# A change to a kernel

A Trainium2 kernel in Tile. Each change is traced through the code before it is run; then its result is given, and at the end why.

## The inputs

From the reference program:

~~~python
D_MODEL = 1024
BATCH = 1
SEQ = 2048
DEPTH = 1
MEM_LEN = 256
RMS_EPS = 1e-6
RW_HEADS = 8
RW_HEAD_DIM = 64
RW_WIDTH = RW_HEADS * RW_HEAD_DIM
DECAY_LORA = 64
AAA_LORA = 64
LNX_EPS = 64e-5
L2_EPS = 1e-12
SW_HEADS = 8
SW_KV_HEADS = 2
SW_GROUP = SW_HEADS // SW_KV_HEADS
SW_HEAD_DIM = 64
SW_WIDTH = SW_HEADS * SW_HEAD_DIM
SW_KV_WIDTH = SW_KV_HEADS * SW_HEAD_DIM
WINDOW = 128
BLOCK = 128
ROPE_THETA = 10000.0
NEG_INF = -1e30
X_HEADS = 4
X_HEAD_DIM = 128
X_WIDTH = X_HEADS * X_HEAD_DIM
N_BRANCHES = 3
IN_SPLITS = (RW_WIDTH, RW_WIDTH, RW_WIDTH, DECAY_LORA, AAA_LORA, RW_WIDTH,
             SW_WIDTH, SW_KV_WIDTH, SW_KV_WIDTH, SW_WIDTH,
             X_WIDTH, X_WIDTH,
             N_BRANCHES * D_MODEL)
IN_WIDTH = sum(IN_SPLITS)
kernel_name = 'hybrid_rwkv7_swa_sink_memxattn_gated'
~~~

The reference program's inputs, by name, type and shape:

~~~text
x: float32 [1, 2048, 1024]
mem: float32 [1, 256, 1024]
positions: int32 [1, 2048]
norm_g: float32 [1, 1024]
mem_norm_g: float32 [1, 1024]
w_in: float32 [1, 1024, 7552]
mu_rkv: float32 [1, 3, 512]
mu_wa: float32 [1, 2, 64]
w0: float32 [1, 512]
w2: float32 [1, 64, 512]
a0: float32 [1, 512]
a2: float32 [1, 64, 512]
k_k: float32 [1, 512]
k_a: float32 [1, 512]
r_k: float32 [1, 8, 64]
lnx_g: float32 [1, 512]
lnx_b: float32 [1, 512]
q_norm_g: float32 [1, 64]
k_norm_g: float32 [1, 64]
sinks: float32 [1, 8]
xq_norm_g: float32 [1, 128]
xk_norm_g: float32 [1, 128]
w_mem_kv: float32 [1, 1024, 1024]
w_proj_a: float32 [1, 512, 1024]
w_proj_b: float32 [1, 512, 1024]
w_proj_c: float32 [1, 512, 1024]
w_out: float32 [1, 1024, 1024]
~~~

## The kernel

This version passes the check below. Parts that the changes do not touch are left out, as marked.

~~~python
import math
from contextlib import ExitStack
import numpy as np
import concourse.bass as bass
import concourse.tile as tile
from concourse import mybir
F32 = mybir.dt.float32
F32R = mybir.dt.float32r
BF16 = mybir.dt.bfloat16
I32 = mybir.dt.int32
AF = mybir.ActivationFunctionType
ALU = mybir.AluOpType
AX = mybir.AxisListType
PSUM = bass.MemoryType.PSUM
T, D, M = 2048, 1024, 256
# ... lines 16 to 21 stand in the diff
DEC = 0.5 * math.exp(-0.5)
B_R, B_K, B_V, B_WA, B_ZA, B_Q, B_SK, B_SV, B_ZB, B_XQ, B_ZC, B_G = 0, 4, 8, 12, 13, 17, 21, 22, 23, 27, 31, 35
PV = {}
_n = 0
for _name, _w in (("norm_g", 8), ("mem_norm_g", 8), ("mu_r", 4), ("mu_k", 4), ("mu_v", 4), ("mu_wa", 1),
                  ("w0", 4), ("a0", 4), ("k_k", 4), ("k_a", 4), ("r_k", 4), ("lnx_g", 4), ("lnx_b", 4),
                  ("q_g", 1), ("k_g", 1), ("xq_g", 1), ("xk_g", 1)):
    PV[_name] = (_n, _w)
    _n += _w
NPV = _n
LAT = {"PE": 200, "DVE": 45, "ACT": 35, "POOL": 80, "SP": 30}
NAMES = {mybir.EngineType.PE: "PE", mybir.EngineType.DVE: "DVE", mybir.EngineType.Activation: "ACT",
         mybir.EngineType.Pool: "POOL", mybir.EngineType.SP: "SP"}
class Step:
    def __init__(self, ins, masks):
        self.ins, self.eng = ins, NAMES[ins.engine]
# ... lines 38 to 44 stand in the diff
        return isinstance(self.ins, mybir.InstDMA)
    @staticmethod
    def region(ap, masks):
        t, dims = ap.tensor, tuple(tuple(d) for d in ap.ap)
        if not hasattr(t, "source_name"):
            return None
        if t._space != bass.MemoryType.SB:
            return t.name, 1, 1, dims, t._space == PSUM, ap.dtype
        row = math.prod(list(t.shape)[1:])
        key = dims, ap.offset, row
        if key not in masks:
            p, f = divmod(ap.offset, row)
            m = 1 << f
            for st, n in reversed(dims[1:]):
                if st:
                    m = sum(m << st * i for i in range(n)) if st * n < 4096 else -1
            masks[key] = sum(1 << q for q in range(p // 32, (p + dims[0][1] - 1) // 32 + 1)), m
        return (t.name, *masks[key], dims, False, ap.dtype)
    def n(self, r):
        return math.prod(d[1] for d in r[3][1:])
    def cost_PE(self):
        out, mov, w = self.writes[0], *self.reads[:2]
        n = self.n(out)
# ... lines 68 to 89 stand in the diff
        two = len(self.reads) > 1
        self.dur = (1300 if n > 256 else 900 if n > 64 else 450 + 150 * n) if two else 180 + 0.8 * n
        self.busy = self.dur + 80
    def cost_SP(self):
        self.dur, self.busy = 2200, 420
def steps(instructions, manual, ahead=1000):
    out, masks, seen, byname, opener = [], {}, {}, {}, {}
    for ins in instructions:
        if isinstance(ins, mybir.BassTilePoolBoundary):
            continue
        s = Step(ins, masks)
        for rs, w in ((s.reads, False), (s.writes, True)):
            for name, parts, words, _, psum, _ in rs:
                s.before |= {q for q, w2, p2, m2 in seen.get(name, ()) if (w or w2 or psum) and q is not s and p2 & parts and m2 & words}
        for name, parts, words, *_ in s.reads:
            seen.setdefault(name, []).append((s, False, parts, words))
        for name, parts, words, *_ in s.writes:
            old = seen.setdefault(name, [])
            old[:] = [x for x in old if x[0] is s or x[2] & ~parts or x[3] & ~words] + [(s, True, parts, words)]
        s.before |= {byname[x] for x in manual.get(ins.name, ())}
        s.before |= {opener.setdefault(r[0], s) for r in s.writes + s.reads} - {s}
        for b in s.before:
            b.after.append(s)
        byname[ins.name] = s
        s.rank = len(out)
        if any(r[0].startswith("whl") and (s.bytes or r[5] == F32R) for r in s.writes):
            s.rank = max(s.rank - ahead, min(s.rank, 15))
        if s.eng != "PE" and any(r[4] for r in s.reads):
            s.rank -= 600
        if s.eng == "DVE" and s.writes and s.writes[0][0].startswith(("ibc", "Yi")):
            s.rank += 500
        out.append(s)
    return out
class Tag:
    def __init__(self, bufs):
        self.free, self.queue = [None] * bufs, []
def lay_out(tc, todo):
    metas = {tag: meta.bufs for p in tc.info.pools if p.space != bass.MemoryType.DRAM for tag, meta in p.tag_meta.items()}
    source = {t.name: t.source_name for t in tc.info.tiles}
# ... lines 129 to 134 stand in the diff
            if source[r[0]] in tags and r[0] not in opened:
                opened.add(r[0])
                s.opens.append(r[0])
                tags[source[r[0]]].queue.append(r[0])
    left = {name: len(u) for name, u in users.items()}
    heads = {tag: 0 for tag in tags}
    clock = {e: 0.0 for e in NAMES.values()}
    ready, parked = {e: {} for e in clock}, set()
    orders = {e: [] for e in clock}
    missing = {s: len(s.before) for s in todo}
    def seen_by(s, b):
        if b.eng == s.eng:
# ... lines 147 to 153 stand in the diff
                return None
# ... lines 155 to 160 stand in the diff
        if at is None:
            parked.add(s)
            ready[s.eng].pop(s, None)
        else:
            parked.discard(s)
            ready[s.eng][s] = max([at] + [seen_by(s, b) for b in s.before])
    last = {name: {} for name in users}
    for s in todo:
        if not missing[s]:
            offer(s)
    tile, fp32, wires = (128, 128), False, 0
    for _ in todo:
        best = None
        for e, rs in ready.items():
            if rs:
                at = max(clock[e], min(rs.values()))
                if best is None or at < best[0]:
                    best = at, e
        at, e = best
# ... lines 180 to 186 stand in the diff
            if s.dense and fp32:
                clock[e] += 95
            elif s.tile != tile and s.tile[1] < 128:
                clock[e] += 49
            tile, fp32 = s.tile, not s.dense
        else:
            clock[e] = at + s.busy
        s.end = at + s.dur
        if s.bytes:
            wires = s.end = max(wires, s.end) + s.bytes / 330
        del ready[e][s]
        orders[e].append(s)
        again = set()
        for name in s.opens:
# ... lines 201 to 203 left out
            again.add(tag)
        for name in {r[0] for r in s.reads + s.writes}:
            if e not in last[name] or last[name][e].end < s.end:
                last[name][e] = s
            left[name] -= 1
            if not left[name] and source[name] in tags:
                tags[source[name]].free.append(name)
                again.add(source[name])
        for a in s.after:
            missing[a] -= 1
            if not missing[a]:
                offer(a)
        if again:
# ... lines 217 to 224 stand in the diff
            tc.add_manual_dep(b.ins, a.ins.name, how, reason="order")
def build(tc, A, nsb=4):
    nc = tc.nc
    es = ExitStack()
    V, S, G, PE = nc.vector, nc.scalar, nc.gpsimd, nc.tensor
    def pool(name, bufs, **kw):
# ... lines 231 to 237 stand in the diff
    gp_ = pool("gp", NG)
    bp = pool("bp", 1)
    cp = pool("cp", 1)
    xp = pool("xp", 1)
    def g2(dt=F32, shape=(128, TB)):
        return gp_.tile(list(shape), dt, name="g2")
    ps = pool("ps", 1, space=PSUM)
    def mm_ps():
        return ps.tile([128, 512], F32, name="mm", bufs=2)
    def rw_ps():
        return ps.tile([128, 512], F32, name="rw", bufs=2)
    def s_ps():
        return ps.tile([128, 512], F32, name="as_", bufs=2)
    def o_ps():
        return ps.tile([128, 512], F32, name="oo", bufs=1)
    manual = {}
    def behind(later, earlier, done=False):
        manual.setdefault(later.ins.name, []).append(earlier.ins.name)
        tc.add_manual_dep(later.ins, earlier.ins.name, mybir.DependencyInfo(
            mybir.DependencyClass.Sync if done else mybir.DependencyClass.NoSync, mybir.DependencyReason.DATA), reason="order")
    def const(name, shape, src=None):
        t = (bp if name == "ident" else fp if name == "eye32" else cp).tile(shape, F32, name="c_" + name)
        nc.sync.dma_start(t, A[name] if src is None else src)
# ... lines 261 to 266 left out
    ident = const("ident", [128, 128])
# ... lines 268 to 274 left out
                xt = g2() if h else rp.tile([128, TB], F32, name="rt", bufs=NRT)
# ... lines 276 to 278 left out
    bones = const("bones", [128, 2])
# ... lines 280 to 283 left out
    def pcol(name, i=0):
        o, w = PV[name]
        return pv[:, o + i:o + i + 1]
# ... lines 287 to 295 left out
    def dcol(name, i=0):
        return dv[:, DV[name][0] + i:DV[name][0] + i + 1]
# ... lines 298 to 309 left out
    def rpow(out, in_, add, scale=1.0):
# ... lines 311 to 316 left out
    dp = pool("dp", 1, space=bass.MemoryType.DRAM)
    kept = {}
    def wblock(src, key=None):
        w = wp.tile([128, 2, 512], F32R, name="whl")
        if key in kept:
            nc.sync.dma_start(w.bitcast(F32), kept[key])
            return w[:, 0], w[:, 1]
        raw = wp.tile([128, 512], F32, name="whl")
        nc.sync.dma_start(raw, src)
        S.activation(w[:, 0], raw, AF.Copy)
        V.tensor_tensor(w[:, 1], raw, w[:, 0].bitcast(F32), op=ALU.subtract)
        if key is not None and nsb > 1:
            kept[key] = dp.tile([128, 2, 512], F32, name=f"k{len(kept)}")
            nc.sync.dma_start(kept[key], w.bitcast(F32))
        return w[:, 0], w[:, 1]
    def wtiles(src, k, key=None):
        for b in range(2):
            hi, lo = (t.rearrange("p (k c) -> p k c", k=k // 2) for t in wblock(src[:, b * 512:(b + 1) * 512], key and key + (b,)))
# ... lines 335 to 342 left out
    def norm_T(src_rows, ntile, g, hi, lo, ahead=None):
# ... lines 344 to 352 left out
        for h in range(0, ntile, 2):
            xs = ahead[h // 2] if ahead else load(h)
            for i, xt in zip((h, h + 1), xs):
                for u in range(2):
                    sq = rp.tile([128, 512], BF16, name="ibc", bufs=2)
                    if ahead and u:
                        V.tensor_tensor_reduce(sq, xt[u], xt[u], 1.0, 0.0, ALU.mult, ALU.add, ss[:, i, u:u + 1])
                    else:
                        S.activation(sq, xt[u], AF.Square, accum_out=ss[:, i, u:u + 1])
            V.tensor_tensor(rs[:, h:h + 2], ss[:, h:h + 2, 0], ss[:, h:h + 2, 1], op=ALU.add)
            rpow(rs[:, h:h + 2], rs[:, h:h + 2], EPS, 1.0 / D)
            for i, xt in zip((h, h + 1), xs):
                for u in range(2):
                    V.tensor_scalar(xt[u], xt[u], rs[:, i:i + 1], None, op0=ALU.mult)
            for k in range(0, 8, 2):
                pt = (s_ps if ahead and k % 4 else rw_ps)().rearrange("p (k t) -> p k t", k=2)
                for kk in range(2):
                    for i, xt in enumerate(xs):
                        PE.transpose(pt[:, kk, i * 128:(i + 1) * 128], xt[k // 4][:, (k + kk) % 4 * 128:(k + kk) % 4 * 128 + 128], ident)
                for kk in range(2):
                    o = slice(h * 128, (h + 2) * 128)
                    a, b = (t[(k + kk) // 2][:, (k + kk) % 2, o] if isinstance(t, list) else t[:, k + kk, o] for t in (hi, lo))
                    S.activation(a, pt[:, kk, :256], AF.Copy, scale=g[:, k + kk:k + kk + 1])
                    V.scalar_tensor_tensor(b, pt[:, kk, :256], g[:, k + kk:k + kk + 1], a.bitcast(F32), op0=ALU.mult, op1=ALU.subtract)
    def proj(blk, hT, n=TB):
        o = mm_ps()
        gemm3(o[:, :n], [(w, (hT[0][:, k, :n], hT[1][:, k, :n])) for k, w in enumerate(wtiles(A["w_in"][blk], 8, ("in", blk)))])
        return o
    def tok_stat(sq, nh, ntile, out):
# ... lines 382 to 387 stand in the diff
        w = 128 // nh
        rep = tmp()[:, :ntile * 128]
        V.tensor_copy(rep.rearrange("p (a b) -> p a b", b=w), st[:, :ntile * nh].unsqueeze(2).to_broadcast([128, ntile * nh, w]))
        for i in range(ntile):
            PE.transpose(out[:, i * 128:(i + 1) * 128], rep[:, i * 128:(i + 1) * 128], ident)
    cosT = bp.tile([128, TB], F32, name="cosT")
    sinT = bp.tile([128, TB], F32, name="sinT")
    def rope_tables(b):
        TWO_PI = 2 * math.pi
        parts, rest = [], TWO_PI
        for _ in range(3):
            m, e = math.frexp(rest)
            q = math.ldexp(math.floor(m * 512), e - 9)
            parts.append(q)
            rest -= q
        parts.append(float(np.float32(rest)))
        if True:
            o = slice(b * TB, (b + 1) * TB)
            pi = g2(I32)
            nc.sync.dma_start(pi, A["positions"][:, o].to_broadcast([128, TB]))
            an = g2()
            V.tensor_copy(an, pi)
            V.tensor_scalar(an, an, ropec[:, 0:1], None, op0=ALU.mult)
            ni = g2(I32)
# ... lines 412 to 414 left out
            for c in parts:
                V.scalar_tensor_tensor(an, nf, -c, an, op0=ALU.mult, op1=ALU.add)
            nj = g2(I32)
            V.tensor_scalar(nj, an, 1.0 / TWO_PI, None, op0=ALU.mult)
            V.tensor_copy(nf, nj)
            for c in parts:
                V.scalar_tensor_tensor(an, nf, -c, an, op0=ALU.mult, op1=ALU.add)
            V.tensor_scalar(an, an, math.pi, -math.pi, op0=ALU.min, op1=ALU.max)
            S.activation(nf, an, AF.Sin)
            V.tensor_scalar(sinT, nf, ropec[:, 1:2], None, op0=ALU.mult)
            S.activation(nf, an, AF.Sin, scale=0.5)
            V.tensor_tensor(nf, nf, nf, op=ALU.mult)
            V.tensor_scalar(cosT, nf, -2.0, 1.0, op0=ALU.mult, op1=ALU.add)
    HALVES = [(i + 16) % 32 for i in range(32)]
    def rope(out, u):
        sh = g2()
        V.stream_shuffle(sh, u, HALVES)
        V.tensor_tensor(u, u, cosT, op=ALU.mult)
        V.tensor_tensor(sh, sh, sinT, op=ALU.mult)
        V.tensor_tensor(out, u, sh, op=ALU.add)
    Kd = [dp.tile([128, 2, M], F32, name=f"mk{h}") for h in range(4)]
    Vd = dp.tile([128, 2, 512], F32, name="mv")
    def hT_tiles():
        return (hp.tile([128, 8, TB], F32R, name="hH"), hp.tile([128, 8, TB], F32R, name="hL"))
    def mem_norm():
# ... lines 440 to 445 stand in the diff
            o = mm_ps()[:, :M]
            gemm3(o, [(w, (mT[0][k], mT[1][k])) for k, w in enumerate(wtiles(A["w_mk"][h], 8))])
            sq = g2()[:, :M]
            S.activation(sq, o, AF.Square)
            kg = g2()[:, :M]
            S.activation(kg, o, AF.Copy, scale=dcol("xg"))
            kgs[h] = sq, kg
        def stats(h):
            st = s_ps()
            tok_stat(kgs[h][0], 1, 2, st)
            rs = xp.tile([128, 8], F32, name="st8", bufs=2)
# ... lines 457 to 459 left out
        def scaled(h):
# ... lines 461 to 464 left out
            km = rp.tile([128, 2, M], F32R, name="km", bufs=2)
            S.activation(km[:, 0], kg, AF.Copy)
            V.tensor_tensor(km[:, 1], kg, km[:, 0].bitcast(F32), op=ALU.subtract)
            nc.sync.dma_start(Kd[h], km.bitcast(F32))
        o = [o_ps(), s_ps()]
        for h in range(6):
# ... lines 471 to 480 left out
            for k in range(4 * h - 16, 4 * h - 12):
                wh, wl = wblock(A["w_mv"][k])
# ... lines 483 to 493 left out
    G.memset(carry[0], 0.0)
    Sst = bp.tile([128, 4, 64], F32, name="Sst")
    G.memset(Sst, 0.0)
    Pt = cp.tile([128, NC_, 65], F32, name="Pt")
    G.memset(Pt, 1.0)
    def chunks(t):
        return t.rearrange("p (c t) -> p c t", t=C)
    def shift(o, blk, mu, omu, sb, tag, bufs=1):
        t = rp.tile([128, TB], F32, name=tag, bufs=bufs)
        S.activation(t, o, AF.Copy, scale=omu)
        V.scalar_tensor_tensor(t[:, 1:], o[:, :TB - 1], mu, t[:, 1:], op0=ALU.mult, op1=ALU.add)
        V.scalar_tensor_tensor(t[:, 0:1], carry[sb % 2][:, blk:blk + 1], mu, t[:, 0:1], op0=ALU.mult, op1=ALU.add)
        V.tensor_copy(carry[1 - sb % 2][:, blk:blk + 1], o[:, TB - 1:TB])
        return t
    def tmp(tag="rt", bufs=NRT):
        return rp.tile([128, TB], F32, name=tag, bufs=bufs)
    EV, OD = slice(0, 64), slice(64, 128)
    pend = []
    def rwkv_prep(p, i, Z, sb, hT, lwla, group):
        def big(name):
            if not i:
                return rp.tile([128, NC_, 128], F32, name=name)
            t = wp.tile([128, NC_, 128], F32, name="whl")
            G.memset(t[:, 0, 0:1], 0.0)
# ... lines 518 to 532 stand in the diff
        S.activation(ta, pa, AF.Tanh, scale=0.5, bias=dcol("ha0", p))
        V.tensor_scalar(th, th, 1.0, None, op0=ALU.add)
        cum = tmp()
        V.tensor_tensor_scan(cum, smask, th, 0.0, ALU.mult, ALU.add)
        S.activation(Pt[:, :, 1:], chunks(cum), AF.Exp, scale=-DEC)
        Pl = xp.tile([128, NC_], F32, name="Pl", bufs=4)
        S.activation(Pl, Pt[:, :, C], AF.Copy)
        iP = tmp()
        S.activation(iP, cum, AF.Exp, scale=DEC)
        while pend:
# ... lines 543 to 545 left out
        S.activation(sq, k, AF.Square, scale=pcol("k_k", p))
        st = rw_ps()
        tok_stat(sq, 2, 4, st)
        rs = xp.tile([128, 8], F32, name="st8", bufs=2)
        V.tensor_scalar(rs, st[:, :8], 1e-24, None, op0=ALU.max)
        V.reciprocal(rs, rs)
        rs2 = rw_ps()
        bcast_T(rs2, rs, 2, 4)
        kkh = tmp()
        V.tensor_scalar(kkh, k, dcol("hk_k", p), None, op0=ALU.mult)
        t1 = tmp()
        V.tensor_tensor(chunks(t1), chunks(kkh), Pt[:, :, :C], op=ALU.mult)
        for Q, h in ((QE, EV), (QO, OD)):
            V.scalar_tensor_tensor(Q[h, :, :C], chunks(t1)[h], -2.0, chunks(rs2)[h], op0=ALU.mult, op1=ALU.mult)
        t2 = tmp()
        V.scalar_tensor_tensor(t2, ta, 1.0, kkh, op0=ALU.add, op1=ALU.mult)
        for s, h in ((0, EV), (1, OD)):
            V.tensor_tensor(bk[h, :, s], chunks(t2)[h], chunks(iP)[h], op=ALU.mult)
        f = tmp()
        S.activation(f, ta, AF.Identity, scale=dcol("hk_a", p), bias=dcol("ohk_a", p))
        V.tensor_tensor(k, k, f, op=ALU.mult)
        for s, h in ((1, EV), (0, OD)):
            V.tensor_tensor(bk[h, :, s], chunks(k)[h], chunks(iP)[h], op=ALU.mult)
        rpj = proj(B_R + p, hT)
# ... lines 570 to 577 stand in the diff
            for c in range(4):
                for (Q, h, oh), g in zip(two, gs):
                    PE.matmul(g[:, c], BK[h, c0 + c], Q[h, c0 + c], start=True, stop=True)
            for (Q, h, oh), g in zip(two, gs):
                V.tensor_tensor(AB[h, c0:c0 + 4], g[h], gmask[h].unsqueeze(1).to_broadcast([64, 4, 128]), op=ALU.mult)
                V.tensor_tensor(Q[oh, c0:c0 + 4], g[oh], gmask[oh].unsqueeze(1).to_broadcast([64, 4, 128]), op=ALU.mult)
        Nc = rp.tile([128, NC_, 32], F32, name="Nc")
        for q in range(4):
            qs = slice(32 * q, 32 * q + 32)
            S.activation(Nc[qs], AB[qs, :, 32 * (q % 2):32 * (q % 2) + 32], AF.Copy)
        yield 6.862
        Y = rp.tile([128, NC_, 32], F32, name="Yi")
        V.tensor_copy(Y, eye32.unsqueeze(1).to_broadcast([128, NC_, 32]))
        for s in range(31):
            n = 31 - s
            bc = rp.tile([128, NC_, 32], F32, name="ibc", bufs=2)
            V.stream_shuffle(bc[:, :, :n], Nc[:, :, s + 1:], [s] * 32)
            V.tensor_tensor(bc[:, :, :n], bc[:, :, :n], Y[:, :, s:s + 1].to_broadcast([128, NC_, n]), op=ALU.mult)
            V.tensor_tensor(Y[:, :, s + 1:], Y[:, :, s + 1:], bc[:, :, :n], op=ALU.add)
        yield 18.909
        X = rp.tile([128, NC_, 32], F32, name="ibc", bufs=2)
        V.transpose(X.rearrange("p a b -> p (a b)"), Y.rearrange("p a b -> p (a b)"))
        for q in range(4):
            qs = slice(32 * q, 32 * q + 32)
# ... lines 602 to 613 stand in the diff
        halves = [(slice(b, b + 32), slice(b + 32, b + 64)) for b in (0, 64)]
        for c in range(NC_):
            for u, l in halves:
# ... lines 617 to 628 stand in the diff
        Zc = Z[:, i].rearrange("p e (c o) v -> p e c o v", o=2)
        for o, h in enumerate((EV, OD)):
            S.activation(Zc[OD, 0, :, o], pv_[h, :, 0], AF.Copy)
            S.activation(Zc[EV, 1, :, o], pv_[h, :, 1], AF.Copy)
        for c in range(NC_):
            for u, l in halves:
                PE.matmul(po[u, c], R[l, c], Y[l, c], start=True, stop=True)
        for u, l in halves:
            S.activation(AB[u, :, 32:64], po[u, :NC_], AF.Copy)
# ... lines 638 to 644 stand in the diff
        HH = [(i, e, h, g) for i, g in enumerate(group) for e, h in ((0, EV), (1, OD))]
        ycs = []
        def burst(ms, prev=None, after=()):
            for m in ms:
                for u in after:
                    behind(m, u, True)
                if prev:
                    behind(m, prev)
                after, prev = (), m
            return prev
        def yslot(i, c, e):
            return yps[OD if (c + e) % 2 else EV, i, c % per // 2, e]
        def from_u(c):
            return [PE.matmul(yslot(i, c, e), g[2][h, c, C:], Z[h, i, e, c], start=False, stop=i == n - 1 and c % per == per - 1) for i, e, h, g in HH]
        upds = []
        for c in range(NC_):
            if c % per == 0:
                yps = ps.tile([128, n, per // 2, 2, C], F32, name="yps", bufs=1)
            pw = rw_ps()[:, :n * C].rearrange("p (i t) -> p i t", i=n)
            prev = burst([PE.matmul(pw[h, i], g[1][e][:, c, :C], Z[:, i, e, c], start=True, stop=True) for i, e, h, g in HH], None, upds)
            burst([PE.matmul(yslot(i, c, e), g[1][e][:, c, C:], Z[:, i, e, c], start=i == 0 and c % per == 0, stop=False) for i, e, h, g in HH], prev)
            W = rp.tile([128, n, C], F32, name="W", bufs=1)
            V.tensor_copy(W, pw)
            SP = rp.tile([128, n, C], F32, name="SP", bufs=1)
            for i, e, h, g in HH:
                S.activation(SP[h, i], Z[h, i, e, c], AF.Copy, scale=g[4][h, c:c + 1])
            pu = rw_ps()[:, :n * C].rearrange("p (i t) -> p i t", i=n)
            prev = burst([PE.matmul(pu[h, i], g[2][h, c, :C], W[h, i], start=True, stop=True) for i, e, h, g in HH])
            if c % per:
                prev = burst(from_u(c - 1), prev)
# ... lines 675 to 681 stand in the diff
            if c % per == per - 1:
                burst(from_u(c), prev, upds[:1])
                mean = xp.tile([128, 8], F32, name="st8", bufs=2)
                V.tensor_reduce(mean, yps.rearrange("p i t e v -> p (i t e) v"), axis=AX.X, op=ALU.add)
                V.tensor_scalar(mean, mean, 1.0 / C, None, op0=ALU.mult)
                for i in range(n):
                    if c < per:
                        ycs.append(tmp())
                    V.tensor_tensor(chunks(ycs[i])[:, c // per * per:(c // per + 1) * per], yps[:, i].rearrange("p t e v -> p (t e) v"),
                                    mean[:, i * per:(i + 1) * per].unsqueeze(2).to_broadcast([128, per, C]), op=ALU.subtract)
        for (p, _, _, _, _, yt), yc in zip(group, ycs):
            ysq = tmp()
            S.activation(ysq, yc, AF.Square)
            var = xp.tile([128, 8], F32, name="var", bufs=2)
            V.tensor_reduce(var, chunks(ysq), axis=AX.X, op=ALU.add)
            rpow(var, var, 64e-5, 1.0 / C)
            z = silu2(B_ZA + p, hT)
            def rest(p=p, yt=yt, yc=yc, var=var, z=z):
                V.tensor_tensor(chunks(yc), chunks(yc), var.unsqueeze(2).to_broadcast([128, NC_, C]), op=ALU.mult)
                pt = rw_ps()
                for i in range(4):
                    PE.transpose(pt[:, i * 128:(i + 1) * 128], yc[:, i * 128:(i + 1) * 128], ident)
                yn = tmp()
                S.activation(yn[EV], pt[EV], AF.Identity, scale=dcol("hlnx_g", p)[EV], bias=dcol("hlnx_b", p)[EV])
                yo, po_ = (t.rearrange("p (i a t) -> p i a t", a=2, t=C) for t in (yn[OD], pt[OD]))
# ... lines 707 to 716 left out
        S.activation(t, o, AF.Tanh, scale=0.5)
        V.scalar_tensor_tensor(t, t, 1.0, o, op0=ALU.add, op1=ALU.mult)
# ... lines 719 to 723 left out
        V.tensor_tensor(b, y, a.bitcast(F32), op=ALU.subtract)
        yh.append(a)
        yl.append(b)
    def cross_head(h, sb, hT, yh, yl):
# ... lines 728 to 734 left out
        V.tensor_tensor(ql, o, qh.bitcast(F32), op=ALU.subtract)
# ... lines 736 to 745 left out
        for t2 in range(2):
            sp = s_ps().rearrange("p (a m) -> p a m", a=2)
            for i in range(2):
                tk = slice((2 * t2 + i) * 128, (2 * t2 + i + 1) * 128)
# ... lines 750 to 779 left out
        V.tensor_tensor(z, oo, z, op=ALU.mult)
# ... lines 781 to 795 left out
        S.activation(kg, kp, AF.Copy, scale=pcol("k_g"))
# ... lines 797 to 804 left out
        V.tensor_tensor(kg, kg, bc, op=ALU.mult)
# ... lines 806 to 824 left out
        S.activation(qg, qp, AF.Copy, scale=pcol("q_g"))
# ... lines 826 to 866 left out
        V.tensor_scalar(dn, dn, 2.0, None, op0=ALU.mult)
# ... lines 868 to 886 left out
        V.tensor_tensor(z, ops_, z, op=ALU.mult)
# ... lines 888 to 892 left out
        S.activation(t, gp, AF.Tanh, scale=0.5)
        return t
    def merge(i, yh, yl, accs, hT, first=False, orange=range(8), gates=None):
        for o in orange:
            yield 3.718
            w = [t.rearrange("p (k c) -> p k c", k=4) for t in wblock(A["w_proj"][i, o], ("proj", i, o))]
# ... lines 899 to 901 left out
            if first:
                acc = mp.tile([128, TB], F32, name="mB")
                V.scalar_tensor_tensor(acc, g, 1.0, pp, op0=ALU.add, op1=ALU.mult)
                accs.append(acc)
            else:
                V.scalar_tensor_tensor(g, g, 1.0, pp, op0=ALU.add, op1=ALU.mult)
                V.tensor_tensor(accs[o], accs[o], g, op=ALU.add)
    def output(sb, accs):
        mh, ml = [], []
        for o in range(8):
            a = g2(F32R)
            S.activation(a, accs[o], AF.Copy)
            b = mp.tile([128, TB], F32R, name="mB")
            V.tensor_tensor(b, accs[o], a.bitcast(F32), op=ALU.subtract)
            mh.append(a)
# ... lines 917 to 930 stand in the diff
                V.scalar_tensor_tensor(xr, op[tt], 0.5, xr, op0=ALU.mult, op1=ALU.add)
                nc.scalar.dma_start(A["out"][rows, n * 512:(n + 1) * 512], xr)
    def masks():
        for t, n in ((gmask, "gmask"), (amask, "amask")):
            full = g2()[:, :t.shape[1]]
            nc.sync.dma_start(full, A[n])
            G.tensor_copy(t, full)
    def x_norm(sb):
        t = hT_tiles()
        norm_T(lambda i: A["x"][sb * TB + i * 128:sb * TB + (i + 1) * 128, :], 4, pcols("norm_g"), *t, ahead=None if sb else x0)
# ... lines 941 to 953 stand in the diff
        def stream_r():
            n = 2 if sb else 1
            for p0 in range(0, 4, n):
                group, Z = [], rp.tile([128, 2, 2, NC_, C], F32, name="Z")
                for p in range(p0, p0 + n):
                    yield from rwkv_prep(p, p - p0, Z, sb, hT, lwla, group)
                yield from rwkv_chain(group, Z, hT, yas)
            while pend:
                pend.pop(0)()
            yield 0.412
        def stream_f():
            for h in range(4):
                yield from cross_head(h, sb, hT, *yc_)
            rope_tables(sb)
            yield from swa_kv(sb, hT)
            yield 6.938
            for j in range(4):
                yield from weave(swa_pair(j, sb, hT, *yb), merge(2, *yc_, accs, hT, first=True, orange=(2 * j, 2 * j + 1)))
            yield from merge(1, *yb, accs, hT)
            for o in range(8):
                gates.append(gate(0, o, hT))
# ... lines 975 to 979 left out
        for _ in weave(stream_r(), slower(stream_f(), 1.531)):
# ... lines 981 to 983 left out
        for _ in merge(0, *ya, accs, hT, gates=gates):
# ... lines 985 to 994 left out
        live.sort(key=lambda x: x[:2])
# ... lines 996 to 1006 left out
def perm64():
    return np.concatenate([np.r_[0:16], np.r_[32:48], np.r_[16:32], np.r_[48:64]])
def host(inputs):
    f = np.float32
    g = {k: np.asarray(v)[0] if k not in ("x", "mem", "positions") else np.asarray(v) for k, v in inputs.items()}
    pm = perm64()
    w = g["w_in"]
    cols = np.arange(w.shape[1])
    for base, n in ((2176, 8), (2688, 2)):
        cols[base:base + 64 * n] = (base + 64 * np.arange(n)[:, None] + pm[None, :]).ravel()
    w = w[:, cols]
    A = {}
    A["w_in"] = w.reshape(8, 128, 59, 128).transpose(2, 1, 0, 3).reshape(59, 128, 1024)
    A["w_proj"] = np.stack([g["w_proj_" + b].reshape(4, 128, 8, 128).transpose(2, 1, 0, 3).reshape(8, 128, 512) for b in "abc"])
    A["w_out"] = g["w_out"].reshape(8, 128, 2, 512).transpose(2, 0, 1, 3)
    A["w_mk"] = g["w_mem_kv"][:, :512].reshape(8, 128, 4, 128).transpose(2, 1, 0, 3).reshape(4, 128, 1024)
    A["w_mv"] = g["w_mem_kv"][:, 512:].reshape(8, 128, 512)
    A["x"] = g["x"][0]
    A["mem"] = g["mem"][0]
    A["positions"] = g["positions"]
    pvs = {"norm_g": g["norm_g"], "mem_norm_g": g["mem_norm_g"], "mu_r": g["mu_rkv"][0], "mu_k": g["mu_rkv"][1],
           "mu_v": g["mu_rkv"][2], "mu_wa": g["mu_wa"].reshape(-1), "w0": g["w0"], "a0": g["a0"], "k_k": g["k_k"],
           "k_a": g["k_a"], "r_k": g["r_k"].reshape(-1), "lnx_g": g["lnx_g"], "lnx_b": g["lnx_b"],
           "q_g": np.tile(g["q_norm_g"][pm], 2), "k_g": np.tile(g["k_norm_g"][pm], 2),
# ... lines 1031 to 1037 stand in the diff
    kj = np.arange(256)[None, :]
    A["amask"] = np.where((kj > pI) & (kj <= pI + 128), 0.0, -1e30).astype(f)
    A["bones"] = (pI // 64 == np.arange(2)[None, :]).astype(f)
    A["eye32"] = (pI % 32 == np.arange(32)[None, :]).astype(f)
    ch = pm[np.arange(128) % 64]
    inv = INV[ch % 32]
    A["ropec"] = np.stack([inv, np.where(ch < 32, -1.0, 1.0).astype(f)], axis=1)
    return {k: np.ascontiguousarray(v) for k, v in A.items()}
INV = (10000.0 ** (-np.arange(32) / 32)).astype(np.float32)
# ... lines 1047 to 1053 stand in the diff
        A[n] = nc.dram_tensor("in_" + n, a.shape, mybir.dt.from_np(a.dtype), kind="ExternalInput").ap()
    A["out"] = nc.dram_tensor("out_0", (T, D), F32, kind="ExternalOutput").ap()
    with tile.TileContext(nc) as tc:
        build(tc, A)
    r = run_bass_kernel_spmd(nc, [arrays], core_ids=[0])
    return r.results[0]["out_0"].reshape(1, T, D)
~~~

## The check

Each version is built for the chip and then run in the instruction-level simulator with its race detector on. The run must end, and the outputs must be finite and agree with the reference within bounds. A version can fail by a data race, a semaphore race, a deadlock, NaN or inf, wrong values, a read of memory that it has not written, or a refusal by the build. The simulator fills memory that was never written with NaN and refuses most reads of bytes that still belong to an earlier tile. Tile gives a tile its slot at its first write; tiles of one tag take their slots in the order in which the code first writes them, while other ready work may be reordered; a deadlock over slots is found when the kernel is built.

## Change 1, to the kernel above

~~~diff
--- before.py
+++ after.py
@@ -16,6 +16,8 @@
 TB = 512
 NG = 12
 NRT = 6
+PASSES = 5
+RING = 10
 C = 64
 NC_ = TB // C
 EPS = 1e-6
@@ -38,7 +40,7 @@
         self.reads, self.writes = ([self.region(a.bass_ap, masks) for a in aps if getattr(a, "bass_ap", None) is not None]
                                    for aps in (ins.ins, ins.outs))
         self.reads, self.writes = ([r for r in l if r] for l in (self.reads, self.writes))
-        self.before, self.after, self.opens, self.end = set(), [], [], None
+        self.before, self.after, self.opens, self.end, self.held = set(), [], [], None, set()
         self.bytes = 512 * self.n((self.writes + self.reads)[0]) if self.is_dma() else 0
         getattr(self, "cost_" + ("SP" if self.bytes else self.eng))()
     def is_dma(self):
@@ -68,22 +70,26 @@
         self.tile = tuple(128 if r[3][0][1] > 64 else 64 if r[3][0][1] > 32 else 32 for r in (mov, out))
         self.dense = mov[5] == F32R
         if self.dense:
-            self.busy = 14 + 0.424 * n
+            self.busy = max(110, 13.5 + 0.417 * n)
         elif self.ins.is_transpose:
-            self.busy = 108 if self.tile[0] == 128 else 55
+            self.busy = 109 if self.tile[0] == 128 else 63
         elif self.tile[1] == 128:
-            self.busy = 223 + max(0, n - 128) * 1.7 if self.tile[0] == 128 else 175 + max(0, n - 128) * 0.9
+            self.busy = 223 + max(0, n - 128) * 1.7
         else:
-            self.busy = max(58, 0.86 * n)
+            self.busy = max(58, 0.86 * n) if self.tile[1] > 32 else 34
         self.dur = max(270, self.busy + 160)
     def cost_ACT(self):
         r = self.reads[0]
-        self.dur = (170 if r[4] else 206) + 0.83 * self.n(r) + 90 * (len(self.reads) - 1 + len(self.writes) - 1)
+        self.dur = (170 if r[4] else 206) + 0.83 * self.n(r) + 90 * max(0, len(self.reads) - 1)
+        if self.ins.func == AF.Sin:
+            self.dur += 1300
         self.busy = self.dur - 85
     def cost_DVE(self):
         r, two = self.reads[0] if self.reads else self.writes[0], sum(self.n(x) > 1 for x in self.reads) > 1
         slow = two or r[4] or type(self.ins).__name__ not in ("InstTensorScalarPtr", "InstTensorCopy", "InstMemset")
         self.dur = 155 + (1.05 if slow else 0.53) * self.n(r) + 30 * (len(self.reads) - 1)
+        if getattr(self.ins, "is_tensor_tensor_scan", False):
+            self.dur = 150 + 2.1 * self.n(r)
         self.busy = max(60, self.dur - 85)
     def cost_POOL(self):
         n = self.n(self.writes[0])
@@ -129,6 +135,7 @@
     tags = {tag: Tag(b) for tag, b in metas.items()}
     users, opened = {}, set()
     for s in todo:
+        s.opens, s.held = [], set()
         for name in {r[0] for r in s.reads + s.writes}:
             users.setdefault(name, []).append(s)
         for r in s.writes:
@@ -147,7 +154,7 @@
             return 0 if s.eng == "PE" else b.end + 30
         return b.end + LAT[s.eng]
     def room(s):
-        at = 0.0
+        at, s.held = 0.0, set()
         for name in s.opens:
             t = tags[source[name]]
             if t.queue[heads[source[name]]] != name or not t.free:
@@ -155,6 +162,7 @@
             old = t.free[0]
             if old:
                 at = max([at] + [seen_by(s, b) for b in last[old].values()])
+                s.held = s.held | set(last[old].values())
         return at
     def offer(s):
         at = room(s)
@@ -180,7 +188,7 @@
         can = [s for s, t in ready[e].items() if t <= at]
         s = min(can, key=lambda s: s.rank)
         if e == "PE":
-            s = min(can, key=lambda s: (s.dense, fp32 and s.tile != tile, s.rank))
+            s = min(can, key=lambda s: (fp32 and s.tile != tile, s.rank))
             if s.tile != tile:
                 at += 95
             clock[e] = at + s.busy
@@ -217,8 +225,38 @@
             for a in [a for rs in (parked, *ready.values()) for a in rs if any(source[n] in again for n in a.opens)]:
                 offer(a)
     return orders
+def latest(orders):
+    due = {}
+    for l in orders.values():
+        for s in l:
+            due[s] = float("inf")
+    final = max(s.end for s in due)
+    following = {}
+    for l in orders.values():
+        for a, b in zip(l, l[1:]):
+            following[a] = b
+    back = {}
+    for s in due:
+        for b in s.before | s.held:
+            back.setdefault(b, []).append(s)
+    for s in sorted(due, key=lambda s: -(s.end - s.dur)):
+        t = final - s.dur
+        if s in following and s.eng == "PE":
+            t = min(t, due[following[s]] - max(s.busy, following[s].end - following[s].dur - (s.end - s.dur) if s.eng == "PE" and False else s.busy))
+        for a in back.get(s, ()):
+            t = min(t, due[a] - s.dur - (0 if a.eng == s.eng == "PE" else 30 if a.eng == s.eng else LAT[a.eng]))
+        due[s] = t
+    return due
 def order(tc, manual):
-    orders = lay_out(tc, steps(list(tc.nc.cur_bb.bb.instructions), manual))
+    todo = steps(list(tc.nc.cur_bb.bb.instructions), manual)
+    tries = []
+    for _ in range(PASSES):
+        orders = lay_out(tc, todo)
+        tries.append((max(s.end for l in orders.values() for s in l), len(tries), orders))
+        due = latest(orders)
+        for s in todo:
+            s.rank = due[s]
+    orders = min(tries, key=lambda t: t[:2])[2]
     how = mybir.DependencyInfo(mybir.DependencyClass.NoSync, mybir.DependencyReason.DATA)
     for l in orders.values():
         for a, b in zip(l, l[1:]):
@@ -231,7 +269,7 @@
         return es.enter_context(tc.tile_pool(name=name, bufs=bufs, **kw))
     fp = pool("fp", 1)
     hp = pool("hp", 1)
-    wp = pool("wp", 8)
+    wp = pool("wp", RING)
     rp = pool("rp", 1)
     yp = pool("yp", 4)
     mp = pool("mp", 9)
@@ -382,6 +420,8 @@
         rhs = bones if nh == 2 else ones1
         for i in range(ntile):
             PE.matmul(out[:, i * nh:(i + 1) * nh], sq[:, i * 128:(i + 1) * 128], rhs, start=True, stop=True)
+    bones2 = cp.tile([128, 128], F32R, name="bones2")
+    V.tensor_copy(bones2.rearrange("p (a b) -> p a b", b=64), bones.unsqueeze(2).to_broadcast([128, 2, 64]))
     ones1 = cp.tile([128, 1], F32, name="ones1")
     V.memset(ones1, 1.0)
     def bcast_T(out, st, nh, ntile):
@@ -440,6 +480,24 @@
         m4 = [[mp.tile([128, 2, M], F32R, name="mB") for _ in range(4)] for _ in range(2)]
         norm_T(None, 2, pcols("mem_norm_g"), *m4, ahead=[mem0])
         return [[t[k // 2][:, k % 2] for k in range(8)] for t in m4]
+    LRd = dp.tile([128, 4, 512], F32, name="lr")
+    def low_rank():
+        for i, h, l in ((0, EV, OD), (1, OD, EV)):
+            raw, hi, lo = g2(), g2(F32R), g2(F32R)
+            nc.sync.dma_start(raw, A["w2a2"][i])
+            S.activation(hi, raw, AF.Copy)
+            G.memset(lo[l].bitcast(F32), 0.0)
+            V.tensor_tensor(lo[h], raw[h], hi[h].bitcast(F32), op=ALU.subtract)
+            for u, t in ((0, hi), (1, lo)):
+                nc.sync.dma_start(LRd[:, 2 * i + u], t.bitcast(F32))
+    def low_split(t):
+        out = []
+        for h, l in ((EV, OD), (OD, EV)):
+            x = rp.tile([128, TB], F32R, name="lr%d" % len(out))
+            S.activation(x[h], t[h], AF.Copy)
+            V.tensor_tensor(x[l], t[h], x[h].bitcast(F32), op=ALU.subtract)
+            out.append(x)
+        return out
     def mem_kv(mT):
         kgs, sts = {}, {}
         def keys(h):
@@ -518,15 +576,14 @@
             return t
         QE, QO, AB, BK = (big(n) for n in ("QE", "QO", "AB", "BK"))
         bk = BK.rearrange("p c (s t) -> p c s t", t=C)
-        bkT = BK.rearrange("p c f -> p (c f)").rearrange("p (e c t) -> p e c t", e=2, t=C)
         kp = proj(B_K + p, hT)
         k = shift(kp, B_K + p, pcol("mu_k", p), dcol("omu_k", p), sb, "rk_")
-        w2a2 = xp.tile([128, 128], F32, name="rep", bufs=2)
-        nc.sync.dma_start(w2a2, A["w2a2"][:, p * 128:(p + 1) * 128])
-        pw = rw_ps()
-        PE.matmul(pw, w2a2[EV], lwla[EV], start=True, stop=True)
-        pa = rw_ps()
-        PE.matmul(pa, w2a2[OD], lwla[OD], start=True, stop=True)
+        w4 = xp.tile([128, 4, 128], F32R, name="w4", bufs=2)
+        nc.sync.dma_start(w4.bitcast(F32), LRd[:, :, p * 128:(p + 1) * 128])
+        pw, pa = rw_ps(), rw_ps()
+        for i, o in enumerate((pw, pa)):
+            for u in range(2):
+                PE.matmul(o, w4[:, 2 * i + u], lwla[i], start=u == 0, stop=u == 1)
         th = tmp()
         S.activation(th, pw, AF.Tanh, scale=0.5, bias=dcol("hw0", p))
         ta = tmp()
@@ -570,8 +627,16 @@
         r = shift(rpj, B_R + p, pcol("mu_r", p), dcol("omu_r", p), sb, "rr_")
         for Q, h in ((QE, EV), (QO, OD)):
             V.tensor_tensor(Q[h, :, C:], chunks(r)[h], Pt[h, :, 1:], op=ALU.mult)
-        V.tensor_tensor(r, r, k, op=ALU.mult)
+        V.scalar_tensor_tensor(r, r, dcol("hr_k", p), k, op0=ALU.mult, op1=ALU.mult)
+        rkh, rkl = (rp.tile([128, TB], F32R, name="rt", bufs=NRT) for _ in range(2))
+        S.activation(rkh, r, AF.Copy)
+        V.tensor_tensor(rkl, r, rkh.bitcast(F32), op=ALU.subtract)
         yield 12
+        pb = rw_ps()
+        PE.matmul(pb, bones2, rkh, start=True, stop=False)
+        PE.matmul(pb, bones2, rkl, start=False, stop=True)
+        yt = yp.tile([128, TB], F32, name="ya")
+        S.activation(yt, pb, AF.Copy)
         for c0 in range(0, NC_, 4):
             two = ((QE, EV, OD), (QO, OD, EV))
             gs = [rw_ps().rearrange("p (c t) -> p c t", c=4) for _ in two]
@@ -602,12 +667,11 @@
             S.activation(AB[qs, :, 32 * (q % 2):32 * (q % 2) + 32], Y[qs], AF.Copy)
         vp = proj(B_V + p, hT)
         v = shift(vp, B_V + p, pcol("mu_v", p), dcol("omu_v", p), sb, "rk_")
-        pks = [chunks(rw_ps()) for _ in range(2)]
+        pks = [rw_ps().rearrange("p (c t) -> p c t", c=4) for _ in range(2)]
         for c in range(NC_):
-            for pk, h in zip(pks, (EV, OD)):
-                PE.transpose(pk[:, c], BK[h, c], ident[h, h])
-        for e in range(2):
-            S.activation(bkT[:, e], pks[e], AF.Copy)
+            PE.transpose(pks[c // 4][:, c % 4], BK[:, c], ident)
+        for k in range(2):
+            S.activation(BK[:, 4 * k:4 * k + 4], pks[k], AF.Copy)
         R = rp.tile([128, NC_, 32], F32, name="ibc", bufs=2)
         pr = rw_ps().rearrange("p (c t) -> p c t", t=32)
         po = pr[:, NC_:]
@@ -617,12 +681,7 @@
                 PE.matmul(pr[l, c], AB[u, c, 32:64], X[u, c], start=True, stop=True)
         for u, l in halves:
             V.tensor_copy(R[l], pr[l, :NC_])
-        pb = rw_ps()
-        rkb = xp.tile([128, 2, 64], F32, name="rep", bufs=2)
-        V.tensor_scalar(rkb, bones.unsqueeze(2).to_broadcast([128, 2, 64]), dcol("hr_k", p), None, op0=ALU.mult)
-        PE.matmul(pb, rkb.rearrange("p a b -> p (a b)"), r, start=True, stop=True)
-        yt = yp.tile([128, TB], F32, name="ya")
-        V.tensor_tensor(yt, pb, v, op=ALU.mult)
+        V.tensor_tensor(yt, yt, v, op=ALU.mult)
         pv_ = rw_ps().rearrange("p (c e v) -> p c e v", c=NC_ // 2, e=2)
         for c in range(NC_ // 2):
             PE.transpose(pv_[:, c].rearrange("p e v -> p (e v)"), v[:, 2 * c * C:2 * (c + 1) * C], ident)
@@ -638,7 +697,7 @@
         yield 2.967
         for e, h in ((0, EV), (1, OD)):
             S.activation(Z[h, i, e, 0], Sst[h, p], AF.Copy)
-        group.append((p, (QE, QO), AB, bkT, Pl, yt))
+        group.append((p, (QE, QO), AB, BK, Pl, yt))
     def rwkv_chain(group, Z, hT, yas):
         n = len(group)
         per = NC_ // n
@@ -675,7 +734,7 @@
             V.tensor_copy(Z[EV, :n, 0, c], pu[EV])
             upd = V.tensor_copy(Z[OD, :n, 1, c], pu[OD])
             pS = rw_ps()[:, :n * C].rearrange("p (i t) -> p i t", i=n)
-            prev = burst([PE.matmul(pS[h, i], g[3][:, e, c], Z[:, i, e, c], start=True, stop=True) for i, e, h, g in HH], prev, [upd])
+            prev = burst([PE.matmul(pS[h, i], g[3][:, c, h], Z[:, i, e, c], start=True, stop=True) for i, e, h, g in HH], prev, [upd])
             upds = [V.scalar_tensor_tensor(Sst[h, g[0]] if c == NC_ - 1 else Z[h, i, e, c + 1], pS[h, i], g[4][h, c:c + 1], SP[h, i], op0=ALU.mult, op1=ALU.add)
                     for i, e, h, g in HH]
             yield 4.247
@@ -917,14 +976,20 @@
             ml.append(b)
         for n in range(2):
             op = [mm_ps(), s_ps(), mm_ps(), s_ps()]
-            for k in range(8):
-                wh, wl = wblock(A["w_out"][n, k], ("out", n, k))
+            last = n == 1 and sb == nsb - 1
+            ws = [wblock(A["w_out"][n, k], ("out", n, k)) for k in range(8)] if last else None
+            def add(k, tt, wh, wl):
+                tk = slice(tt * 128, (tt + 1) * 128)
+                PE.matmul(op[tt], mh[k][:, tk], wh, start=k == 0, stop=False)
+                PE.matmul(op[tt], mh[k][:, tk], wl, start=False, stop=False)
+                PE.matmul(op[tt], ml[k][:, tk], wh, start=False, stop=k == 7)
+            for k in range(0 if last else 8):
+                w = wblock(A["w_out"][n, k], ("out", n, k))
                 for tt in range(4):
-                    tk = slice(tt * 128, (tt + 1) * 128)
-                    PE.matmul(op[tt], mh[k][:, tk], wh, start=k == 0, stop=False)
-                    PE.matmul(op[tt], mh[k][:, tk], wl, start=False, stop=False)
-                    PE.matmul(op[tt], ml[k][:, tk], wh, start=False, stop=k == 7)
+                    add(k, tt, *w)
             for tt in range(4):
+                for k in range(8 if last else 0):
+                    add(k, tt, *ws[k])
                 rows = slice(sb * TB + tt * 128, sb * TB + (tt + 1) * 128)
                 xr = g2()
                 nc.scalar.dma_start(xr, A["x"][rows, n * 512:(n + 1) * 512])
@@ -941,13 +1006,15 @@
         return t
     mT = mem_norm()
     hT = x_norm(0)
+    low_rank()
     masks()
     for _ in mem_kv(mT):
         pass
     for sb in range(nsb):
         wa = proj(B_WA, hT)
-        lwla = shift(wa, B_WA, pcol("mu_wa"), dcol("omu_wa"), sb, "lwla")
+        lwla = shift(wa, B_WA, pcol("mu_wa"), dcol("omu_wa"), sb, "rt", NRT)
         S.activation(lwla[EV], lwla[EV], AF.Tanh)
+        lwla = low_split(lwla)
         yas = []
         ya, yb, yc_ = ([], []), ([], []), ([], [])
         accs = []
@@ -1031,7 +1098,7 @@
            "xq_g": g["xq_norm_g"], "xk_g": g["xk_norm_g"]}
     A["pv"] = np.concatenate([pvs[n].reshape(PV[n][1], 128).T for n in PV], axis=1)
     A["sinks"] = np.broadcast_to(g["sinks"][None, :], (128, 8))
-    A["w2a2"] = np.concatenate([g["w2"], g["a2"]], axis=0)
+    A["w2a2"] = np.stack([np.concatenate([g[n], g[n]], axis=0) for n in ("w2", "a2")])
     A["ident"] = np.eye(128, dtype=f)
     pI, cI = np.arange(128)[:, None], np.arange(128)[None, :]
     A["gmask"] = np.where(cI < 64, pI % 64 < cI, pI % 64 <= cI - 64).astype(f)
@@ -1047,7 +1114,7 @@
 def kernel(**inputs):
     import concourse.bacc as bacc
     from concourse.bass_utils import run_bass_kernel_spmd
-    nc = bacc.Bacc("TRN2", target_bir_lowering=False, num_devices=1)
+    nc = bacc.Bacc("TRN2", target_bir_lowering=False, num_devices=1, dynamic_dma_scratch_size=1024)
     arrays, A = {}, {}
     for n, a in host(inputs).items():
         arrays["in_" + n] = a
~~~

### Trace

1. The hunks, in order.
- Constants: `PASSES`, `RING`.
- `Step`, cost functions, `lay_out`, `room`, PE pick: new field `held`, new timings.
- `latest`, `order`: five layouts, ranks replaced, shortest kept; NoSync edges only.
- `wp`: tag `whl` goes from 8 to 10 slots.
- `bones2`: new F32R constant in `cp`, written by VectorE.
- `LRd`, `low_rank`, `low_split`: new DRAM tile, `g2` tiles, tags `lr0`, `lr1`.
- `rwkv_prep` low-rank part: `bkT` removed, tag `w4`, two PSUM groups in `rw`, loop variable `i`.
- Bonus term: `rkh`, `rkl` in tag `rt`, `pb` in `rw`, `yt` in `ya` written earlier.
- BK transposes: full 128x128, loop variable `k`.
- Old `pb`/`rkb` block removed; `yt *= v`.
- `group` holds `BK`; chain reads `g[3][:, c, h]`.
- `output`: last half reordered, eight `whl` blocks held.
- Main: `low_rank()`, `lwla` moves to tag `rt`, `low_split`.
- Host: `w2a2` becomes [2,128,512]; DMA scratch 1024 bytes.

2. Loop variable `i` in `rwkv_prep(p, i, Z, ...)`. The new line `for i, o in enumerate((pw, pa)):` stands in the body of `rwkv_prep`, so it rebinds the parameter `i`. After the loop `i == 1` in every call. Which uses come before and which after? `big()` tests `if not i`, but the generator `QE, QO, AB, BK = (big(n) ...)` is unpacked above the loop and sees the true value. The later uses are `Zc = Z[:, i].rearrange(...)` and `S.activation(Z[h, i, e, 0], Sst[h, p], AF.Copy)`. Both now address slot 1. Lines 543 to 545 are left out, and no printed line restores `i`.

3. First trip, sb = 0: `n = 2 if sb else 1` gives n = 1, p0 = 0, call `rwkv_prep(0, 0, Z, ...)`. `Z` is a fresh tile [128, 2, 2, 8, 64] f32, 8 KiB a partition, of which slot 0 is the first 4 KiB. The prep writes V into `Z[OD, 1, 0]` and `Z[EV, 1, 1]`, and the state into `Z[EV, 1, 0, 0]` and `Z[OD, 1, 1, 0]`. Index 1 is inside the shape, so nothing is out of bounds at build. Slot 0 gets no write.

4. `rwkv_chain` with n = 1: `HH` enumerates `group`, so i = 0. At c = 0 the first matmul is `PE.matmul(pw[h, i], g[1][e][:, c, :C], Z[:, i, e, c], ...)`, which reads `Z[:, 0, 0, 0]` on all 128 partitions. Who wrote those bytes under this tile? The only writes to slot 0 in the chain, `V.tensor_copy(Z[EV, :n, 0, c], pu[EV])`, `upd = V.tensor_copy(Z[OD, :n, 1, c], pu[OD])` and the `upds`, come later and depend on this matmul through `W` and `pu`. So the read meets unwritten memory. `Z` is in `rp`, whose address range is its own; on this first allocation no earlier `Z` owned the bytes. The read is certain on every schedule.

5. Later trips. For sb = 0, p0 = 1..3, the new `Z` takes the one slot again; slot 0 then holds the previous `Z`'s chain writes, a read of an earlier tile's bytes, which the simulator refuses. For sb ≥ 1, n = 2: both preps write slot 1, the second over the first, and slot 0 is stale once more. The tile itself is written first (slot 1), so it is opened before the read and the build has no reason to stall on it.

6. Loop variable `k`: `for k in range(2)` rebinds the shifted key tile. The last uses of `k` as a tile are `bk[h, :, s] = chunks(k)*iP` and `scalar_tensor_tensor(r, r, dcol("hr_k", p), k, ...)`, both above the loop; the old later `pb` block is gone. Closed.

7. BK transpose. Old: `bkT[:, e, c]` is the transpose of `BK[h, c]` ([64,128] to [128,64]). New: `BK[:, c]` [128,128] transposed whole, column j being old partition j, so columns 0:64 are EV and 64:128 OD. `g[3][:, c, h]` picks just that. Four fp32 transposes fill one 2 KiB bank; two banks use both `rw` slots; each copy back overwrites chunks 4k..4k+3, whose old contents are read only by matmuls and transposes traced earlier. Equal values.

8. Low-rank product. `hi` is the rounded w2 on both halves. For i = 0, `lo[EV]` is the remainder and `lo[OD]` is zero. `lr0` holds hi(x) on EV and the remainder on OD. u = 0 gives hi·xhi + hi·xlo, u = 1 gives lo·xhi. For i = 1 the halves swap in both `lo` and `lr1`, and they match. All four planes of `LRd` are written before `w4` is loaded, since `low_rank()` precedes the loop. `start=u == 0` opens each group in its own bank. `V.tensor_tensor(x[l], t[h], x[h]...)` has both SBUF inputs at the same start partition, which meets the condition in the Trainium skill, "VectorE: DVE Perf Modes". The DMAs bitcast the F32R side to F32 and `LRd` is F32, so no cast lands on the SP queue. Whether the build accepts a GpSimd memset through an F32 view of an F32R tile, the Trainium skill does not say; `lo` feeds only a DMA.

9. Bonus term. `bones2[p, a*64+b] = bones[p, a]` is block-diagonal ones; `hr_k` moves from the weights into `r`. The sum is the same. `r` is read for `Q[h, :, C:]` before it is overwritten.

10. Slots. Tag `rt` has 6: at `rkh`, `rkl` the tiles th, cum, kkh, t1, t2, f, ta and iP have their last readers traced already, so slots free up, apart from whatever `pend` and the other stream hold. `lwla` in `rt` dies in `low_split`. Tag `ya` (4 slots): `yt` is written earlier but still one per p. Tag `whl`: in the last half eight `w` tiles are live; with nsb = 4 the keys `("out", 1, k)` are in `kept`, so no `raw` is needed, 8 ≤ 10.

11. Space. `whl` grows by 2×4 KiB, `w4` adds 2×2 KiB, `lr0`+`lr1` 4 KiB, `bones2` 0.5 KiB; `lwla` (2 KiB) and `rep` (1 KiB) go. Net about 13.5 KiB, against 15 KiB released by the scratch falling from 16 KiB to 1 KiB. Every printed DMA is on `nc.sync` or `nc.scalar`, which need no software descriptor ring. It fits if the old total did.

12. Scheduler. Every layout offers a step only when `missing[s]` is zero and `room` allows it, so each order respects `before` and the tag queues whatever the ranks. `min(..., key=t[:2])` compares no dicts. `self.ins.func` is read on every non-DMA ACT instruction, and the printed ones are activations. `latest` starts from infinity, so no key is missing.

13. Weighing. Build risks (steps 8, 10, 11) are possible only. The fault of steps 2 to 4 is certain: the first chain matmul reads `Z[:, 0]`, never written. If the simulator lets the NaN fill through on the first `Z`, NaN could be reported first, or the second `Z` is refused as stale. The forecast is a failure on a read of unwritten memory.

Verdict before the run: it reads memory that it has not written, or goes out of bounds (chance of passing: 3 in 100).

### Result

The version read memory that it had not written, or went out of bounds.

~~~text
RuntimeError: Attempt to read data for sbuf tensor Z_732 (id: 135) accessed memory that's uninitialized
~~~

## Trying a fix

Steps 2 to 4 found this fault: the message's tensor `Z_732` is the `Z` whose slot 0 the chain reads, after `for i, o in enumerate((pw, pa)):` rebound the parameter `i` to 1. A repair needs another loop name; the number 135 is only the message's id.

~~~diff
--- before.py
+++ after.py
@@ -582,7 +582,7 @@
         nc.sync.dma_start(w4.bitcast(F32), LRd[:, :, p * 128:(p + 1) * 128])
         pw, pa = rw_ps(), rw_ps()
-        for i, o in enumerate((pw, pa)):
+        for j, o in enumerate((pw, pa)):
             for u in range(2):
-                PE.matmul(o, w4[:, 2 * i + u], lwla[i], start=u == 0, stop=u == 1)
+                PE.matmul(o, w4[:, 2 * j + u], lwla[j], start=u == 0, stop=u == 1)
         th = tmp()
         S.activation(th, pw, AF.Tanh, scale=0.5, bias=dcol("hw0", p))
~~~

With `j` as the loop name, `i` stays `p - p0`, so the prep writes `Z[:, 0]` on the first trip and both slots when `n` is 2. No tile or byte is added. The build already got past space and slots, since the simulator ran. What remains is a fault later in the run, in values or a race, that the unwritten read hid; the transposes, bonus and low-rank terms recount as equal, so a pass is likely. Chance of passing: 87 in 100.

The patched version passed the check.

The pass confirms that the rename alone cures the fault in the simulator; the patched version was not run on a chip. The patch adds no explicit order and gives up no part of the change. The equalities that the forecast recounts were checked only within the bounds. `for k in range(2):` in `rwkv_prep` likewise rebinds a local; it is harmless, as the key tile has no later printed use, but a rename would guard it.

## Why change 1 failed

The variable of a Python `for` statement belongs to the whole function, so it replaces a parameter of the same name for the later lines. Before the change, no printed line of `rwkv_prep` rebound `i`, so prep and chain used the same slot of `Z`. The code settles that a chip would be harmed too, since the chain would take state and V from leftover SBUF bytes and give wrong outputs (not run).

The trace in hindsight. The forecast before the first run was right. Step 2 decided it, and steps 3 and 4 followed the index to the read; these hold. Step 2 rested on left-out lines not restoring `i`, which the two runs bear out, since the rename alone turned the failure into a pass. The patched version's pass settles the build doubts of steps 8, 10 and 11. Step 13's doubt is settled too: the simulator refused the uninitialized read rather than letting NaN through. Step 5's later trips were not reached, as the run stopped first. The trace named no second fault, and none showed.

To carry over. When a change adds a `for` loop to the body of a function, check the loop variable against the parameters and locals, and follow each later use of that name to the tile index it selects.
